# A change to a kernel

A Trainium2 kernel in raw Bass. Each change is traced through the code before it is run; then its result is given, and at the end why.

## The inputs

From the reference program:

~~~python
D_MODEL = 2048
BATCH = 1
SEQ = 256
DEPTH = 1
CHUNK = 64
D_MIX = D_MODEL
HG_WIDTH = D_MIX // 2
HG_EXPAND = 128
HG_HEADS = HG_WIDTH // HG_EXPAND
HG_DK = HG_EXPAND
HG_DV = HG_WIDTH // HG_HEADS
MLA_WIDTH = D_MIX - HG_WIDTH
V_DIM = 128
MLA_HEADS = MLA_WIDTH // V_DIM
QK_NOPE = 128
QK_ROPE = 64
QK_DIM = QK_NOPE + QK_ROPE
Q_LORA = 512
KV_LORA = 512
ROPE_THETA = 10000.0
Q_BLOCK = 128
ATTN_SCALE = QK_DIM ** -0.5
D_FF = ((8 * D_MODEL // 3 + 255) // 256) * 256
NORM_EPS = 1e-6
IN_SIZES = (HG_WIDTH, HG_WIDTH, HG_WIDTH, HG_WIDTH, Q_LORA, KV_LORA, QK_ROPE)
D_IN = sum(IN_SIZES)
IN_SPLITS = tuple(int(v) for v in np.cumsum(IN_SIZES)[:-1])
kernel_name = "hymba_style_hgrn2_mla_swiglu"
_drawn_inputs = setup_inputs
def setup_inputs(seed: int = 0) -> dict:
    key = jax.random.key(seed)
    ks = jax.random.split(key, 17)
    f32 = jnp.float32
    def nrm(k, shape, fan_in):
        return jax.random.normal(k, shape, f32) * (fan_in ** -0.5)
    def gain(k, shape):
        return 1.0 + 0.02 * jax.random.normal(k, shape, f32)
    x = jax.random.normal(ks[0], (BATCH, SEQ, D_MODEL), f32)
    offset = jax.random.randint(ks[1], (BATCH, 1), 0, 4096, dtype=jnp.int32)
    positions = offset + jnp.arange(SEQ, dtype=jnp.int32)[None, :]
    return {
        "x": x,
        "positions": positions,
        "attn_norm_w": gain(ks[2], (DEPTH, D_MODEL)),
        "w_in": nrm(ks[3], (DEPTH, D_MODEL, D_IN), D_MODEL),
        "hgrn_lb": 0.5 * jax.random.normal(ks[4], (DEPTH + 1, HG_HEADS * HG_DK), f32),
        "hgrn_norm_w": gain(ks[5], (DEPTH, HG_DV)),
        "mla_q_norm_w": gain(ks[6], (DEPTH, Q_LORA)),
        "w_uq": nrm(ks[7], (DEPTH, Q_LORA, MLA_HEADS * QK_DIM), Q_LORA),
        "mla_kv_norm_w": gain(ks[8], (DEPTH, KV_LORA)),
        "w_ukv": nrm(ks[9], (DEPTH, KV_LORA, MLA_HEADS * (QK_NOPE + V_DIM)), KV_LORA),
        "q_head_norm_w": gain(ks[10], (DEPTH, QK_DIM)),
        "k_head_norm_w": gain(ks[11], (DEPTH, QK_DIM)),
        "w_out": nrm(ks[12], (DEPTH, D_MIX, D_MODEL), D_MIX),
        "ffn_norm_w": gain(ks[13], (DEPTH, D_MODEL)),
        "w_gate_up": nrm(ks[14], (DEPTH, D_MODEL, 2 * D_FF), D_MODEL),
        "w_down": nrm(ks[15], (DEPTH, D_FF, D_MODEL), D_FF),
    }
def setup_inputs(seed=0):
    import zlib
    import numpy as np
    out = dict(_drawn_inputs(seed))
    spreads = {}
    factors = {'attn_norm_w': 4.244,
     'hgrn_norm_w': 5.691,
     'mla_q_norm_w': 8.0,
     'mla_kv_norm_w': 8.0,
     'q_head_norm_w': 8.0,
     'k_head_norm_w': 8.0,
     'ffn_norm_w': 11.998}
    for name, (base, spread) in spreads.items():
        noise = np.random.default_rng([zlib.crc32(name.encode()), seed]).standard_normal(out[name].shape)
        drawn = base * np.exp(spread * noise) if base else spread * noise
        out[name] = __import__('jax').numpy.asarray(drawn.astype(out[name].dtype))
    for name, factor in factors.items():
        out[name] = (out[name] * factor).astype(out[name].dtype)
    return out
~~~

## The kernel

This version passes the check below. Parts that the changes do not touch are left out, as marked.

~~~python
from contextlib import ExitStack
import numpy as np
import concourse.bass as bass
from concourse import mybir
F32 = mybir.dt.float32
F32R = mybir.dt.float32r
I32 = mybir.dt.int32
ALU = mybir.AluOpType
ACT = mybir.ActivationFunctionType
AX = mybir.AxisListType
P = 128
D = 2048
SEQ = 256
NT = SEQ // P
CHUNK = 64
KT = D // P
HG = 1024
GH = 4
GW = GH * P
LORA = 512
HEADS = 8
NOPE, ROPE = 128, 64
QK = NOPE + ROPE
HALF = ROPE // 2
D_FF = 5632
NB = 512
EPS = 1e-6
SCALE = float(QK) ** -0.5
MASKED = -1e30
LEVELS = 6
RING = 4
LEAD = 3
GRAN = 1024
SIDE = 4
LAT_COLS = (384, 384, 320)
LAT_PIECES = ((0, 0, 384, 0, 0), (1, 0, 128, 0, 384), (1, 128, 256, 1, 0), (2, 0, 256, 1, 256), (2, 256, ROPE, 2, 0))
V_ATTN, V_FFN, V_QN, V_KVN, V_HG, V_ROWS = 0, KT, 2 * KT, 2 * KT + 4, 2 * KT + 8, 2 * KT + 9
def main_blocks():
    def rows(n, first=0):
        return [first + P * k for k in range(n)]
    w, at = [], 4 * HG
    for n, cols in enumerate(LAT_COLS):
        w.append(("lat", n, "w_in", at, cols, rows(KT), 2))
        at += cols
    w.append(("hq", 0, "w_in", 0, GW, rows(KT), 2))
    w.append(("hf", 0, "w_in", HG, GW, rows(KT), 2))
    heavy = [("hi", 0, 2 * HG), ("hg", 0, 3 * HG), ("hq", 1, GW), ("hf", 1, HG + GW)]
    for j in range(HEADS // 2):
        w.append(("uq", j, "w_uq", 2 * QK * j, 2 * QK, rows(LORA // P), 2))
        w.append(("ukv", j, "w_ukv", NB * j, NB, rows(LORA // P), 2))
        kind, g, c0 = heavy[j]
        w.append((kind, g, "w_in", c0, GW, rows(KT), 2))
    w.append(("hi", 1, "w_in", 2 * HG + GW, GW, rows(KT), 2))
    w.append(("hg", 1, "w_in", 3 * HG + GW, GW, rows(KT), 2))
    w += [("out1", c, "w_out", NB * c, NB, rows(8, HG) + rows(4), 2) for c in range(4)]
    w += [("out2", c, "w_out", NB * c, NB, rows(4, GW), 2) for c in range(4)]
    return w
BLOCKS = main_blocks()
GRANULES = [(b, k, blk[6]) for b, blk in enumerate(BLOCKS) for k in range(0, len(blk[5]), blk[6])]
G0 = len(GRANULES)
END = {blk[:2]: 1 + max(g for g, x in enumerate(GRANULES) if x[0] == b) for b, blk in enumerate(BLOCKS)}
BLOCK_OF = {blk[:2]: b for b, blk in enumerate(BLOCKS)}
NFF = D_FF // NB
GU = 2 * KT // 2
DOWN_KT = D_FF // P
DN = DOWN_KT // 2
G1 = G0 + NFF * GU
def schedule():
    s = [(-LEAD, ("vec", 0))] + [(j - LEAD, ("x", j)) for j in range(8)]
    s += [(5, ("r1a",)), (6, ("r1b",)), (7, ("vec", 1))]
    s += [(END[("lat", n)], ("lat_in", n)) for n in range(3)]
    for i in range(2):
        e = END[("lat", i + 1)]
        s += [(e + 1, ("lat_a", i)), (e + 2, ("lat_b", i)), (e + 4, ("lat_t", i, 0)), (e + 4, ("lat_t", i, 1))]
    s += [(10, ("angles",)), (11, ("sines",)), (13, ("lb_a", 0)), (14, ("lb_b", 0))]
    s += [(e + 1, ("kr_a",)), (e + 3, ("kr_b",))]
    for j in range(HEADS // 2):
        e = END[("uq", j)]
        s += [(e, ("q_a", j)), (e + 1, ("q_b", j)), (e + 3, ("q_t", j))]
        e = END[("ukv", j)]
        s += [(e, ("k_a", j)), (e + 1, ("k_b", j)), (e + 3, ("k_t", j))]
        for h in (2 * j, 2 * j + 1):
            p = e + 5 + 3 * (h % 2)
            s += [(p, ("scores", h)), (p + 1, ("softmax", h)), (p + 3, ("probs_t", h)), (p + 5, ("attend", h))]
    for g in range(2):
        e = END[("hf", g)]
        s += [(END[("hq", g)], ("hq", g)), (e, ("hf_a", g)), (e + 1, ("hf_b", g))]
        s += [(e + 2, ("turn", g, 0, t)) for t in range(NT)]
        s += [(e + 3, ("turn", g, n, t)) for n in (1, 2) for t in range(NT)]
        p = e + 5
        s += [(p, ("pairs", g, 0))]
        for l in range(1, LEVELS + 1):
            s += [(p, ("lev_a", g, l)), (p + 1, ("lev_b", g, l)), (p + 3, ("pairs", g, l))]
            p += 3 - (g and l % 2)
        s += [(p + 1, ("join_a", g)), (p + 2, ("join_b", g)), (p + 4, ("join7", g)), (p + 5, ("join_c", g)),
              (p + 7, ("join8", g))]
        if not g:
            s += [(p + 9, ("lb_a", 1)), (p + 10, ("lb_b", 1))]
        s += [(END[("hi", g)], ("hi", g)), (END[("hg", g)], ("hg", g))]
        p = max(p + 9, END[("hg", g)] + 2)
        s += [(p, ("o_a", g)), (p + 1, ("o_b", g))]
        p = max(p + 4, END[("ukv", HEADS // 2 - 1)])
        s += [(p, ("o_t", g, 0)), (p, ("o_t", g, 1))]
    for c in range(4):
        s += [(END[("out1", c)], ("out1", c))]
        e = END[("out2", c)]
        s += [(e, ("out2", c)), (e + 2, ("x2", c, 0)), (e + 2, ("x2", c, 1))]
    e = END[("out2", 3)]
    s += [(e + 3, ("r2a",)), (e + 4, ("r2b",))]
    return sorted(s, key=lambda x: x[0])
SCHEDULE = schedule()
MT = [(k + 8) % 12 for k in range(12)]
def loads(g):
    return g // RING + 1
def steps_at(position):
    return [step for p, step in SCHEDULE if p == position]
def side_uses(step):
    kind = step[0]
    if kind in ("x", "x2", "lat_t", "o_t"):
        return [(step, "dve")]
    if kind in ("vec", "turn", "probs_t", "join7", "join8"):
        return [(step, "act")]
    if kind in ("q_t", "k_t"):
        return [(step + (0,), "act"), (step + (1,), "act")]
    if kind in ("pairs", "o_a"):
        return [(step + (t,), "dve") for t in range(NT)]
    if kind in ("scores", "attend"):
        return [(step, "dve")]
    return []
USES = [u for _, step in SCHEDULE for u in side_uses(step)]
USE = {key: n for n, (key, _) in enumerate(USES)}
GIVEN, _given = {}, {"act": 0, "dve": 0}
for _, _step in SCHEDULE:
    if _step[0] != "o_a":
        for _key, _engine in side_uses(("o_a", _step[1]) if _step[0] == "o_b" else _step):
            _given[_engine] += 1
            GIVEN[USE[_key]] = _given[_engine]
SPLITS = [step for _, step in SCHEDULE if step[0] in ("x", "x2", "lat_t", "o_t", "attend")]
SPLIT = {step: n for n, step in enumerate(SPLITS)}
RMS = [step for _, step in SCHEDULE if step[0] in ("r1a", "lat_a", "q_a", "k_a", "o_a", "r2a")]
def squares_of(step):
    return {"r1a": 8, "lat_a": 2, "kr_a": 2, "q_a": 4, "k_a": 4, "o_a": NT * GH, "out2": NT}.get(step[0], 0)
SQUARES = {}
for _, _step in SCHEDULE:
    SQUARES[_step] = sum(squares_of(s) for s in SQUARES) + squares_of(_step)
def split_needed(g):
    b, k, n = GRANULES[g]
    kind, i = BLOCKS[b][:2]
    if (kind, i) == ("lat", 0):
        return SPLIT[("x", k // 2)] + 1
    if kind == "uq":
        return SPLIT[("lat_t", 0, 1)] + 1
    if kind == "ukv":
        return SPLIT[("lat_t", 1, 1)] + 1
    if kind == "out1":
        return max(SPLIT[("attend", HEADS - 1)], SPLIT[("o_t", 0, 1)]) + 1
    if kind == "out2":
        return SPLIT[("o_t", 1, 1)] + 1
    return SPLIT[("x", 7)] + 1
def hybrid_layer(nc, x, positions, attn_norm_w, w_in, hgrn_lb, hgrn_norm_w, mla_q_norm_w, w_uq, mla_kv_norm_w,
                 w_ukv, q_head_norm_w, k_head_norm_w, w_out, ffn_norm_w, w_gate_up, w_down, out):
    weights = {"w_in": w_in[0], "w_uq": w_uq[0], "w_ukv": w_ukv[0], "w_out": w_out[0]}
    w_gu = w_gate_up[0]
    w_dn = w_down[0]
    x_v = x[0].rearrange("(t p) d -> p t d", p=P)
    out_v = out[0].rearrange("(t p) d -> p t d", p=P)
    with ExitStack() as ctx:
        def sb(name, shape, dt=F32, where=ctx):
            return where.enter_context(nc.sbuf_tensor(name, shape, dt))
        def sem(name):
            return ctx.enter_context(nc.semaphore(name))
        raw = sb("raw", [P, RING, GRAN])
        w_hi = sb("w_hi", [P, RING, GRAN], F32R)
        w_lo = sb("w_lo", [P, RING, GRAN], F32R)
        hT_hi = sb("hT_hi", [P, KT, SEQ], F32R)
        hT_lo = sb("hT_lo", [P, KT, SEQ], F32R)
        X = sb("X", [P, NT, D])
        ident = sb("ident", [P, P])
        vec_cols = sb("vec_cols", [P, V_ROWS])
        junk = sb("junk", [P, QK])
        stat = sb("stat", [P, 72])
        r_in = stat[:, 0:2]
        r_ffn = stat[:, 2:4]
        sumsq = stat[:, 4:12]
        std = stat[:, 12:20]
        inv = stat[:, 20:28]
        sumsq_kr = stat[:, 28:30]
# ... lines 188 to 195 left out
        def mb(name, shape, dt=F32):
            return sb(name, shape, dt, mix)
        mT_hi = mb("mT_hi", [P, 12, SEQ], F32R)
        mT_lo = mb("mT_lo", [P, 12, SEQ], F32R)
        lat = mb("lat", [P, NT, LORA])
        stage = mb("stage", [P, 2, NT, 2, QK])
        stage_r = mb("stage_r", [P, 2, NT, 2, ROPE])
        rot = mb("rot", [P, 4, NT, 2, HALF])
        qTr = mb("qTr", [P, HEADS // 2, SEQ])
        kTr = mb("kTr", [P, HEADS // 2, SEQ])
        val = mb("val", [P, NT, HEADS, P])
# ... lines 207 to 223 left out
        hq = lat
# ... lines 225 to 231 left out
        E = mb("E", [P, 2, GH * SEQ])
# ... lines 233 to 245 left out
        main = [[ctx.enter_context(nc.psum_tensor(f"main{p}{t}", [P, NB], F32)) for t in range(NT)] for p in range(2)]
        side = [ctx.enter_context(nc.psum_tensor(f"side{n}", [P, NB], F32)) for n in range(SIDE)]
# ... lines 248 to 263 left out
        s_dchain = sem("s_dchain")
        s_lat = sem("s_lat")
        s_sq = sem("s_sq")
        s_mean = sem("s_mean")
        s_std = sem("s_std")
        s_inv = sem("s_inv")
# ... lines 270 to 289 left out
        FF = len(BLOCKS)
        DOWN = FF + 2 * NFF
        PG, PU = FF % 2, (FF + 1) % 2
        def taken(b):
            return NT * (b // 2 + 1)
        def bank(n):
            return side[n % SIDE]
        N_SMALL = 7
        N_IDENT = 2
        N_CONST = 2 + 3 + 1 + 3 * LEVELS + 1 + 2 + HALF
        @block.sync
        def _(sp):
            def slot_free(g):
                sp.wait_ge(s_hi, g - RING + 1)
                sp.wait_ge(s_lo, g - RING + 1)
            def load_x(c):
                sp.dma_start(X[:, :, c * NB:(c + 1) * NB], x_v[:, :, c * NB:(c + 1) * NB]).then_inc(s_x[c], 16)
            sp.dma_start(vec_rows[0:KT, :], attn_norm_w.rearrange("a (k p) -> (a k) p", p=P)).then_inc(s_attn, 16)
            load_x(0)
            for g, (b, k, n) in enumerate(GRANULES):
# ... lines 310 to 313 left out
                dst = raw[:, g % RING, 0:n * cols].rearrange("p (k c) -> p k c", k=n)
                sp.dma_start(dst, src).then_inc(s_raw[g % RING], 16)
                if g < 3:
                    load_x(g + 1)
# ... lines 318 to 340 left out
        def _(pool):
            made = [0]
            def done(ins):
                made[0] += 1
                ins.then_inc(s_const, 1)
            def settle():
                pool.wait_ge(s_const, made[0])
            done(pool.memset(ident[:, :], 0.0))
            settle()
            done(pool.affine_select(out=ident[:, :], in_=ident[:, :], compare_op=ALU.not_equal, fill=1.0, base=0,
                                    pattern=[[-1, P]], channel_multiplier=1))
            pool.dma_start(lb[:, :, :], hgrn_lb[:, 0:GW].partition_broadcast(P)).then_inc(s_lbin, 16)
            done(pool.memset(mask_add[:, :], 0.0))
            settle()
# ... lines 355 to 381 left out
            pool.wait_ge(s_side, USE[("join8", 0)] + 1)
            pool.dma_start(lb[:, :, :], hgrn_lb[:, GW:2 * GW].partition_broadcast(P)).then_inc(s_lbin, 16)
            pool.wait_ge(s_side, USE[("scores", HEADS - 1)] + 1)
            pool.dma_start(X[:, :, :], x_v).then_inc(s_xagain, 16)
        @block.scalar
        def _(act):
            activation = nc.scalar.activation
            copy = nc.scalar.copy
            def convert(slot, load, g, n=GRAN):
                act.wait_ge(s_raw[slot], 16 * load)
                if not isinstance(g, int) or g >= RING:
                    act.wait_ge(s_used, g - RING + 1)
                copy(w_hi[:, slot, 0:n], raw[:, slot, 0:n]).then_inc(s_hi, 1)
            def block_banks(kind, i):
                act.wait_ge(s_used, END[(kind, i)])
                b = BLOCK_OF[(kind, i)]
                return main[b % 2], s_taken[b % 2]
            def filled(key):
                act.wait_ge(s_side, USE[key] + 1)
                return bank(USE[key])
            n_squares = [0]
            def square(src, total, **kw):
                if n_squares[0]:
                    act.wait_ge(s_sq, n_squares[0])
                n_squares[0] += 1
                n = src.shape[-1]
                activation((junk if n <= QK else wide_junk)[:, 0:n], src, ACT.Square, accum_out=total, **kw).then_inc(s_sq, 1)
            def sums_free(step):
                if RMS.index(step):
                    act.wait_ge(s_mean, RMS.index(step))
            def root(step, n):
                i = RMS.index(step)
                act.wait_ge(s_mean, i + 1)
                activation(guess[:, 0:n], std[:, 0:n], ACT.Ln).then_inc(s_std, 1)
                act.wait_ge(s_std, 2 * i + 1)
                activation(guess[:, 0:n], guess[:, 0:n], ACT.Exp, scale=-0.5).then_inc(s_std, 1)
            def table(name="natural_log_exp_and_others"):
                nc.scalar.preload_act_table_set(name)
            def split_hi(parts):
                for dst, src, col in parts:
                    if col is None:
                        ins = copy(dst, src)
                    else:
                        ins = activation(dst, src, ACT.Copy, scale=vec_cols[:, col:col + 1])
                ins.then_inc(s_thi, 1)
            def small_loads():
                rows = ((V_FFN, ffn_norm_w), (V_QN, mla_q_norm_w), (V_KVN, mla_kv_norm_w), (V_HG, hgrn_norm_w))
                for r, w in rows:
                    v = w.rearrange("a (k p) -> (a k) p", p=P)
                    act.dma_start(more_rows[r - KT:r - KT + v.shape[0], :], v).then_inc(s_small, 16)
                act.dma_start(pos_i[:, :], positions[0].rearrange("(t p) -> p t", p=P),
                              allow_slow_non_contiguous=True).then_inc(s_small, 16)
                act.dma_start(qw_row[:, :], q_head_norm_w[0].partition_broadcast(P)).then_inc(s_small, 16)
                act.dma_start(kw_row[:, :], k_head_norm_w[0].partition_broadcast(P)).then_inc(s_small, 16)
            def step(s):
                kind, a = s[0], s[1:]
                if kind == "vec":
                    lo, hi = ((0, KT), (KT, V_ROWS))[a[0]]
                    copy(vec_cols[:, lo:hi], filled(s)[:, 0:hi - lo]).then_inc(s_given["act"], 1)
                    act.wait_ge(s_given["act"], GIVEN[USE[s]])
                elif kind == "x":
# ... lines 443 to 497 left out
                elif kind == "softmax":
                    h, b = a[0], a[0] % 2
                    act.wait_ge(s_top, h + 1)
                    for t, (lo, hi) in enumerate(((0, P), (P, 3 * P))):
                        activation(probs[:, b, lo:hi], probs[:, b, lo:hi], ACT.Exp, scale=SCALE,
                                   bias=shift[:, 2 * b + t:2 * b + t + 1],
                                   accum_out=total_p[:, 2 * b + t:2 * b + t + 1]).then_inc(s_exp, 1)
                elif kind == "probs_t":
                    copy(probsT[:, a[0] % 2, :], filled(s)[:, 0:3 * P]).then_inc(s_given["act"], 1)
                elif kind == "attend":
                    split_hi([(mT_hi[:, MT[a[0]], :], filled(s)[:, 0:SEQ], None)])
                elif kind in ("hq", "hf_a", "hi", "hg"):
                    ps, read = block_banks(kind[:2], a[0])
                    dst, fn = {"hq": (hq, ACT.Silu), "hf_a": (hlf, ACT.Sigmoid), "hi": (hv, ACT.Copy),
                               "hg": (hgate, ACT.Silu)}[kind]
                    if kind == "hq" and not a[0]:
                        act.wait_ge(s_side, USE[("lat_t", 0, 1)] + 1)
                    if a[0] and kind == "hg":
                        act.wait_ge(s_given["dve"], GIVEN[USE[("o_a", 0, NT - 1)]])
                    for t in range(NT):
                        activation(dst[:, t, :], ps[t][:, :], fn, scale=r_in[:, t:t + 1]).then_inc(read, 1)
                    table("natural_log" if kind == "hf_a" else "natural_log_exp_and_others")
                elif kind == "hf_b":
                    act.wait_ge(s_f, a[0] + 1)
                    activation(hlf[:, :, :], hlf[:, :, :], ACT.Ln).then_inc(s_logf, 1)
                    table()
                elif kind == "turn":
                    g, n, t = a
                    if g:
# ... lines 527 to 532 left out
                    v = E[:, l % 2, :].rearrange("p (n two h) -> p n two h", two=2, h=1 << (l - 1))
                    activation(v[:, :, 0, :], v[:, :, 0, :], ACT.Exp, scale=-1.0)
                    activation(v[:, :, 1, :], v[:, :, 1, :], ACT.Exp).then_inc(s_dec, 1)
                elif kind == "join_b":
                    act.wait_ge(s_arg, (LEVELS + 1) * (a[0] + 1))
                    activation(E[:, 0, :], E[:, 0, :], ACT.Exp, scale=-1.0)
                    activation(E[:, 1, :], hbT[:, :, :].rearrange("p h t -> p (h t)"), ACT.Exp)
                    ends = hbT[:, :, :].rearrange("p h (c t) -> p h c t", t=CHUNK)[:, :, :, CHUNK - 1]
                    activation(chunk_decay[:, :, :], ends, ACT.Exp).then_inc(s_dec, 1)
                elif kind == "join7":
                    src = filled(s)[0:CHUNK, :].rearrange("p (h t c) -> p h t c", h=GH, t=2)
                    copy(hS[0:CHUNK, :, 0:2, CHUNK:P], src).then_inc(s_given["act"], 1)
                elif kind == "join8":
                    copy(hS[:, :, 2, :], filled(s)[:, :].rearrange("p (h t) -> p h t", h=GH))\
                        .then_inc(s_given["act"], 1)
                elif kind == "o_a":
                    sums_free(s)
                    for t in range(NT):
                        ps = filled(s + (t,))
                        for h in range(GH):
                            square(ps[:, h * P:(h + 1) * P], sumsq[:, GH * t + h:GH * t + h + 1])
                elif kind == "o_b":
                    root(("o_a",) + a, NT * GH)
                elif kind == "o_t":
                    g, j = a
                    dst, k = (hT_hi, 12 + 2 * j) if g else (mT_hi, MT[HEADS + 2 * j])
                    split_hi([(dst[:, k:k + 2, :], filled(s)[:, :].rearrange("p (k t) -> p k t", k=2), V_HG)])
                elif kind == "out2":
                    c = a[0]
                    b = BLOCK_OF[s]
                    act.wait_ge(s_taken[b % 2], taken(b))
                    for t in range(NT):
                        square(X[:, t, c * NB:(c + 1) * NB], sumsq_x[:, 4 * t + c:4 * t + c + 1])
                elif kind == "x2":
                    ps, k = filled(s), 4 * a[0] + 2 * a[1]
                    split_hi([(hT_hi[:, k + n, :], ps[:, n * SEQ:(n + 1) * SEQ], V_FFN + k + n) for n in range(2)])
                elif kind == "r2b":
                    root(("r2a",), NT)
            def silu(i):
                act.wait_ge(s_used, G0 + KT // 2 + GU * i)
                for t in range(NT):
                    activation(gate[:, t, :], main[PG][t][:, :], ACT.Silu, scale=r_ffn[:, t:t + 1])\
                        .then_inc(s_taken[PG], 1)
            def split_hidden(i):
                for u in range(2):
                    act.wait_ge(s_turned, 2 * i + u + 1)
                    copy(aT_hi[:, bass.ds(4 * i + 2 * u, 2), :],
                         side[u][:, :].rearrange("p (k t) -> p k t", k=2)).then_inc(s_ahi, 1)
            table("natural_log_exp_and_others")
            for g in range(-LEAD, G0):
                n = g + LEAD
                convert(n % RING, loads(n), n, granule_size(n))
                for s in steps_at(g):
                    step(s)
            for j in range(GU):
                n = G0 + j + LEAD
                convert(n % RING, loads(n), n)
                for s in steps_at(G0 + j):
                    step(s)
                if j == KT // 2:
                    act.wait_ge(s_inv, len(RMS))
                    silu(0)
            with act.Fori(1, NFF) as i:
                for j in range(GU):
                    n = G0 + j + LEAD
                    convert(n % RING, loads(n) + (GU // RING) * i, n + GU * i)
                    if j == 3:
                        split_hidden(i - 1)
                    if j == KT // 2:
                        act.wait_ge(s_taken[PU], taken(FF + 1) + NT * (i - 1))
                        silu(i)
# ... lines 604 to 607 left out
        def _(dve):
            tt, ts, stt = nc.vector.tensor_tensor, nc.vector.tensor_scalar, nc.vector.scalar_tensor_tensor
            chain = [0]
            def link(ins):
                chain[0] += 1
                ins.then_inc(s_dchain, 1)
                dve.wait_ge(s_dchain, chain[0])
            def convert(slot, g, n=GRAN):
                dve.wait_ge(s_hi, g + 1)
                tt(w_lo[:, slot, 0:n], raw[:, slot, 0:n], w_hi[:, slot, 0:n].bitcast(F32), ALU.subtract)\
                    .then_inc(s_lo, 1)
            def block_banks(kind, i):
                dve.wait_ge(s_used, END[(kind, i)])
                b = BLOCK_OF[(kind, i)]
                return main[b % 2], s_taken[b % 2]
            def filled(key):
                dve.wait_ge(s_side, USE[key] + 1)
                return bank(USE[key])
            def split_lo(s, parts):
                dve.wait_ge(s_thi, SPLIT[s] + 1)
                for dst, src, hi, col in parts:
                    if col is None:
                        ins = tt(dst, src, hi.bitcast(F32), ALU.subtract)
                    else:
                        ins = stt(out=dst, in0=src, scalar=vec_cols[:, col:col + 1], in1=hi.bitcast(F32),
                                  op0=ALU.mult, op1=ALU.subtract)
                ins.then_inc(s_tlo, 1)
                dve.wait_ge(s_tlo, SPLIT[s] + 1)
                dve.sem_inc(s_given["dve"], 1)
            def mean(n, width):
                ts(std[:, 0:n], std[:, 0:n], 1.0 / width, EPS, ALU.mult, ALU.add).then_inc(s_mean, 1)
            def sums(s):
                dve.wait_ge(s_sq, SQUARES[s])
            def reciprocal(s, dst, n):
                dve.wait_ge(s_std, 2 * (RMS.index(s) + 1))
                y, e = guess[:, 0:n], polish[:, 0:n]
                link(tt(e, y, y, ALU.mult))
                link(tt(e, e, std[:, 0:n], ALU.mult))
                link(ts(e, e, -0.5, 1.5, ALU.mult, ALU.add))
                tt(dst, y, e, ALU.mult).then_inc(s_inv, 1)
                dve.wait_ge(s_inv, RMS.index(s) + 1)
            def rotate(dst, src):
                n = src.shape[2]
                a, b = src[:, :, :, 0:HALF], src[:, :, :, HALF:ROPE]
                sin = sincos[:, 0, :, :].unsqueeze(2).to_broadcast([P, NT, n, HALF])
                cos = sincos[:, 1, :, :].unsqueeze(2).to_broadcast([P, NT, n, HALF])
                r = [rot[:, m, :, 0:n, :] for m in range(4)]
                tt(r[0], a, cos, ALU.mult)
                tt(r[1], b, sin, ALU.mult)
                tt(r[2], a, sin, ALU.mult)
                link(tt(r[3], b, cos, ALU.mult))
                tt(dst[:, :, :, 0:HALF], r[0], r[1], ALU.subtract)
                return tt(dst[:, :, :, HALF:ROPE], r[2], r[3], ALU.add)
            def angles():
                dve.wait_ge(s_small, 16 * N_SMALL)
                dve.wait_ge(s_const, N_CONST)
                link(nc.vector.tensor_copy(pos_f[:, :], pos_i[:, :]))
                for t in range(NT):
                    for f in range(2):
                        ins = ts(sincos[:, f, t, :], freq[:, :], pos_f[:, t:t + 1], None, ALU.mult)
                link(ins)
                to_int = 1.5 * 2.0 ** 23
                far = 4096.0
                for f, quarter in ((0, 0.0), (1, 0.25)):
                    ins = ts(turns[:, f, :, :], sincos[:, f, :, :], 1.0 / (2.0 * np.pi), quarter, ALU.mult, ALU.add)
                link(ins)
                link(ts(turns[:, :, :, :], turns[:, :, :, :], to_int, to_int, ALU.add, ALU.subtract))
                link(ts(turns_hi[:, :, :, :], turns[:, :, :, :], 1.0 / far, to_int, ALU.mult, ALU.add))
                link(ts(turns_hi[:, :, :, :], turns_hi[:, :, :, :], to_int, far, ALU.subtract, ALU.mult))
                link(tt(turns[:, :, :, :], turns[:, :, :, :], turns_hi[:, :, :, :], ALU.subtract))
                two_pi = 2.0 * np.pi
                c1 = np.floor(two_pi * 2 ** 9) / 2 ** 9
                c2 = np.floor((two_pi - c1) * 2 ** 21) / 2 ** 21
                c3 = two_pi - c1 - c2
                for c in (c1, c2, c3):
                    for n in (turns_hi, turns):
                        flat = [v[:, :, :, :].rearrange("p f t h -> p (f t h)") for v in (sincos, n)]
                        link(stt(out=flat[0], in0=flat[1], scalar=-float(c), in1=flat[0], op0=ALU.mult, op1=ALU.add))
                link(ts(sincos[:, 1, :, :], sincos[:, 1, :, :], float(np.pi / 2), None, ALU.add))
                pi = 3.1415925
                ts(sincos[:, :, :, :], sincos[:, :, :, :], pi, -pi, ALU.min, ALU.max).then_inc(s_angle, 1)
            def step(s):
                kind, a = s[0], s[1:]
                if kind == "x":
                    ps, k = filled(s), 2 * a[0]
                    split_lo(s, [(hT_lo[:, k + n, :], ps[:, n * SEQ:(n + 1) * SEQ], hT_hi[:, k + n, :],
                                  V_ATTN + k + n) for n in range(2)])
                elif kind in ("r1a", "r2a"):
                    src = sumsq if kind == "r1a" else sumsq_x
                    sums(s)
                    link(nc.vector.tensor_reduce(std[:, 0:NT], src[:, :].rearrange("p (t c) -> p t c", t=NT), AX.X,
                                                 ALU.add))
                    mean(NT, D)
                elif kind == "r1b":
                    reciprocal(("r1a",), r_in[:, :], NT)
                elif kind == "r2b":
                    reciprocal(("r2a",), r_ffn[:, :], NT)
                elif kind == "angles":
                    angles()
                elif kind == "lat_a":
                    sums(s)
                    ts(std[:, 0:NT], sumsq[:, 0:NT], 1.0 / LORA, EPS, ALU.mult, ALU.add).then_inc(s_mean, 1)
                elif kind == "lat_in":
                    ps, read = block_banks("lat", a[0])
# ... lines 712 to 717 left out
                elif kind == "lat_b":
                    reciprocal(("lat_a",) + a, inv[:, 0:NT], NT)
                    for t in range(NT):
                        v = latents[a[0]][:, t, :]
                        ts(v, v, inv[:, t:t + 1], None, ALU.mult).then_inc(s_lat, 1)
                elif kind == "lat_t":
                    i, j = a
# ... lines 725 to 739 left out
                elif kind == "lb_b":
                    dve.wait_ge(s_lbexp, a[0] + 1)
                    link(tt(lb_tmp[:, :], lb[:, 0, :], lb[:, 1, :], ALU.add))
                    link(nc.vector.reciprocal(lb_tmp[:, :], lb_tmp[:, :]))
                    link(tt(lb[:, 0, :], lb[:, 0, :], lb_tmp[:, :], ALU.mult))
                    link(ts(lb[:, 1, :], lb[:, 0, :], -1.0, 1.0, ALU.mult, ALU.add))
                    link(ts(lb[:, 0, :], lb[:, 0, :], 1e-19, None, ALU.max))
                elif kind == "q_a":
                    sums(s)
                    ts(std[:, 0:4], sumsq[:, 0:4], 1.0 / QK, EPS, ALU.mult, ALU.add).then_inc(s_mean, 1)
                elif kind == "k_a":
                    sums(s)
                    link(tt(std[:, 0:4].rearrange("p (t h) -> p t h", t=NT),
                            sumsq[:, 0:4].rearrange("p (t h) -> p t h", t=NT),
                            sumsq_kr[:, :].unsqueeze(2).to_broadcast([P, NT, 2]), ALU.add))
                    mean(4, QK)
                elif kind in ("q_b", "k_b"):
                    j, b = a[0], int(kind == "k_b")
                    ps, read = block_banks("uq" if kind == "q_b" else "ukv", j)
                    reciprocal((kind[0] + "_a",) + a, inv[:, 0:4], 4)
                    if j:
                        dve.wait_ge(s_side, USE[(kind[0] + "_t", j - 1, 1)] + 1)
                    if kind == "q_b":
                        for t in range(NT):
                            for h in range(2):
                                ins = stt(out=stage[:, b, t, h, :], in0=ps[t][:, h * QK:(h + 1) * QK],
                                          scalar=inv[:, 2 * t + h:2 * t + h + 1], in1=qw_row[:, :],
                                          op0=ALU.mult, op1=ALU.mult)
                            ins.then_inc(read, 1)
                        dve.wait_ge(read, taken(BLOCK_OF[("uq", j)]))
                        rotate(stage_r[:, b, :, :, :], stage[:, b, :, :, NOPE:QK]).then_inc(s_stage, 1)
                    else:
                        dve.wait_ge(s_val, NT * (j + 1))
                        for t in range(NT):
                            for h in range(2):
                                at = h * (NOPE + P)
                                ins = stt(out=stage[:, b, t, h, 0:NOPE], in0=ps[t][:, at:at + NOPE],
                                          scalar=inv[:, 2 * t + h:2 * t + h + 1], in1=kw_row[:, 0:NOPE],
                                          op0=ALU.mult, op1=ALU.mult)
                            ins.then_inc(read, 1)
                        for t in range(NT):
                            for h in range(2):
                                ins = ts(stage_r[:, b, t, h, :], kr[:, t, :], inv[:, 2 * t + h:2 * t + h + 1], None,
                                         ALU.mult)
                        ins.then_inc(s_stage, 1)
                elif kind == "scores":
                    h, b = a[0], a[0] % 2
                    ps = filled(s)
                    if h >= 2:
                        dve.wait_ge(s_side, USE[("probs_t", h - 2)] + 1)
                    for t, (lo, hi) in enumerate(((0, P), (P, 3 * P))):
                        ins = nc.vector.tensor_tensor_reduce(
                            out=probs[:, b, lo:hi], in0=ps[:, lo:hi], in1=mask_add[:, 2 * P - (hi - lo):2 * P], scale=1.0,
                            scalar=-3.0e38, op0=ALU.add, op1=ALU.max, accum_out=top[:, 2 * b + t:2 * b + t + 1])
                    ins.then_inc(s_given["dve"], 1)
                    dve.wait_ge(s_given["dve"], GIVEN[USE[s]])
                    ts(shift[:, 2 * b:2 * b + 2], top[:, 2 * b:2 * b + 2], -SCALE, None, ALU.mult).then_inc(s_top, 1)
                elif kind == "softmax":
                    h, b = a[0], a[0] % 2
                    dve.wait_ge(s_exp, NT * (h + 1))
                    link(nc.vector.reciprocal(inv_p[:, 2 * b:2 * b + 2], total_p[:, 2 * b:2 * b + 2]))
                    for t, (lo, hi) in enumerate(((0, P), (P, 3 * P))):
                        ins = ts(probs[:, b, lo:hi], probs[:, b, lo:hi], inv_p[:, 2 * b + t:2 * b + t + 1], None,
                                 ALU.mult)
                    ins.then_inc(s_prob, 1)
                elif kind == "attend":
                    k = 4 + a[0]
                    split_lo(s, [(mT_lo[:, MT[a[0]], :], filled(s)[:, 0:SEQ], mT_hi[:, MT[a[0]], :], None)])
                elif kind == "hf_a":
                    g = a[0]
                    b = BLOCK_OF[("hf", g)]
                    dve.wait_ge(s_taken[b % 2], taken(b))
                    if g:
                        dve.wait_ge(s_side, USE[("turn", 0, 1, NT - 1)] + 1)
                    wide = [lb[:, n, :].unsqueeze(1).to_broadcast([P, NT, GW]) for n in range(2)]
                    link(tt(hlf[:, :, :], hlf[:, :, :], wide[1], ALU.mult))
                    tt(hlf[:, :, :], hlf[:, :, :], wide[0], ALU.add).then_inc(s_lbused, 1)
                    dve.wait_ge(s_lbused, g + 1)
                    ts(hk[:, :, :], hlf[:, :, :], -1.0, 1.0, ALU.mult, ALU.add).then_inc(s_f, 1)
                elif kind == "lev_a":
                    g, l = a
                    dve.wait_ge(s_given["act"], GIVEN[USE[("turn", g, 2, NT - 1)]])
                    if l > 2:
                        dve.wait_ge(s_side, USE[("pairs", g, l - 2, NT - 1)] + 1)
                    elif g:
                        dve.wait_ge(s_side, USE[("o_t", g - 1, 1)] + 1)
                    h = 1 << (l - 1)
                    n = GH * SEQ // (2 * h)
                    b_ = hbT[:, :, :].rearrange("p a t -> p (a t)").rearrange("p (n w) -> p n w", w=2 * h)
                    mid = b_[:, :, h - 1:h].to_broadcast([P, n, 2 * h])
                    tt(E[:, l % 2, :].rearrange("p (n w) -> p n w", w=2 * h), b_, mid, ALU.subtract)\
                        .then_inc(s_arg, 1)
                elif kind == "lev_b":
                    g, l = a
# ... lines 834 to 839 left out
                elif kind == "pairs":
                    g, l = a
                    mask = (ident[:, :] if l == 0 else masks[:, l - 1, :]).bitcast(I32)
                    for t in range(NT):
                        ps = filled(s + (t,))
# ... lines 845 to 870 left out
                elif kind == "o_a":
                    sums(s)
                    ts(std[:, 0:NT * GH], sumsq[:, 0:NT * GH], 1.0 / P, EPS, ALU.mult, ALU.add).then_inc(s_mean, 1)
                elif kind == "o_b":
                    g = a[0]
# ... lines 876 to 891 left out
                elif kind in ("out1", "out2"):
# ... lines 893 to 899 left out
                    for t in range(NT):
                        v = X[:, t, c * NB:(c + 1) * NB]
                        tt(v, v, ps[t][:, :], ALU.add).then_inc(read, 1)
                elif kind == "x2":
                    ps, k = filled(s), 4 * a[0] + 2 * a[1]
                    split_lo(s, [(hT_lo[:, k + n, :], ps[:, n * SEQ:(n + 1) * SEQ], hT_hi[:, k + n, :],
                                  V_FFN + k + n) for n in range(2)])
            def multiply_gate(i):
                dve.wait_ge(s_used, G0 + GU + GU * i)
                dve.wait_ge(s_taken[PG], taken(FF) + NT * i)
                for t in range(NT):
                    stt(out=hidden[:, t, :], in0=main[PU][t][:, :], scalar=r_ffn[:, t:t + 1], in1=gate[:, t, :],
                        op0=ALU.mult, op1=ALU.mult).then_inc(s_taken[PU], 1)
            def split_hidden(i):
                for u in range(2):
                    dve.wait_ge(s_ahi, 2 * i + u + 1)
                    at = bass.ds(4 * i + 2 * u, 2)
                    tt(aT_lo[:, at, :], side[u][:, :].rearrange("p (k t) -> p k t", k=2),
                       aT_hi[:, at, :].bitcast(F32), ALU.subtract).then_inc(s_alo, 1)
            def add_down(d):
                b = DOWN + d
                dve.wait_ge(s_used, G1 + DN * (d + 1))
                for t in range(NT):
                    v = X[:, t, d * NB:(d + 1) * NB]
                    tt(v, v, main[b % 2][t][:, :], ALU.add).then_inc(s_taken[b % 2], 1)
            for g in range(-LEAD, G0):
                n = g + LEAD
# ... lines 927 to 952 left out
        def _(pe):
# ... lines 954 to 968 left out
            def use(key):
                n = USE[key]
                if n >= SIDE:
                    pe.wait_ge(s_given[USES[n - SIDE][1]], GIVEN[n - SIDE])
                return bank(n)
            def given(key):
                pe.wait_ge(s_given["act"], GIVEN[USE[key]])
            def turn_x(s, k, where=X):
                ps = use(s)
                for n in range(2):
                    for t in range(NT):
                        at = n * SEQ + t * P
                        m = transpose(ps[:, at:at + P], where[:, t, (k + n) * P:(k + n + 1) * P], ident[:, :])
                m.then_inc(s_side, 1)
            def step(s):
                kind, a = s[0], s[1:]
                if kind == "vec":
# ... lines 986 to 1046 left out
                elif kind == "turn":
# ... lines 1048 to 1051 left out
                    else:
                        pe.wait_ge(s_f if n == 1 else s_logf, g + 1)
                    ps = use(s)
                    for h in range(GH):
# ... lines 1056 to 1107 left out
                elif kind == "o_t":
                    g, j = a
                    pe.wait_ge(s_given["dve"], GIVEN[USE[("o_a", g, NT - 1)]])
                    turn_x(s, 2 * j, E[:, 0, :].rearrange("p (t c) -> p t c", t=NT))
            def lhs_of(kind, ks):
                if kind == "ukv":
                    return mT_hi, mT_lo, [4 + k for k in ks]
                if kind == "out1":
                    return mT_hi, mT_lo, [MT[k] for k in ks]
                if kind == "out2":
                    return hT_hi, hT_lo, [12 + k for k in ks]
                return (mT_hi, mT_lo, ks) if kind == "uq" else (hT_hi, hT_lo, ks)
# ... lines 1120 to 1131 left out
            def turn_hidden(i):
                pe.wait_ge(s_taken[PU], taken(FF + 1) + NT * i)
                for u in range(2):
                    for n in range(2):
                        for t in range(NT):
                            at = n * SEQ + t * P
                            m = transpose(side[u][:, at:at + P], hidden[:, t, (2 * u + n) * P:(2 * u + n + 1) * P],
                                          ident[:, :])
                    m.then_inc(s_turned, 1)
            def gate_and_up(i, first=False):
                for j in range(GU):
                    g = G0 + j
                    if first:
                        for s in steps_at(g):
                            step(s)
                        pe.wait_ge(s_tlo, SPLIT[("x2",) + divmod(min(j, 7), 2)] + 1)
                    elif j == 3:
                        turn_hidden(i - 1)
# ... lines 1150 to 1168 left out
def granule_size(g):
    if g >= G0:
        return GRAN
    b, _, n = GRANULES[g]
    return n * BLOCKS[b][4]
_INS = ["x", "positions", "attn_norm_w", "w_in", "hgrn_lb", "hgrn_norm_w", "mla_q_norm_w", "w_uq", "mla_kv_norm_w",
        "w_ukv", "q_head_norm_w", "k_head_norm_w", "w_out", "ffn_norm_w", "w_gate_up", "w_down"]
def kernel(**inputs):
# ... lines 1177 to 1180 left out
    for name in _INS:
        a = np.ascontiguousarray(inputs[name])
        arrays[f"in_{name}"] = a
        args.append(nc.dram_tensor(f"in_{name}", a.shape, mybir.dt.from_np(a.dtype), kind="ExternalInput").ap())
    args.append(nc.dram_tensor("out_0", (1, SEQ, D), F32, kind="ExternalOutput").ap())
# ... lines 1186 to 1189 left out
~~~

## The check

Each version is built for the chip and then run in the instruction-level simulator with its race detector on. The run must end, and the outputs must be finite and agree with the reference within bounds. A version can fail by a data race, a semaphore race, a deadlock, NaN or inf, wrong values, a read of memory that it has not written, or a refusal by the build. The simulator fills memory that was never written with NaN and refuses most reads of bytes that still belong to an earlier tile.

## Change 1, to the kernel above

~~~diff
--- before.py
+++ after.py
@@ -35,6 +35,7 @@
 LAT_COLS = (384, 384, 320)
 LAT_PIECES = ((0, 0, 384, 0, 0), (1, 0, 128, 0, 384), (1, 128, 256, 1, 0), (2, 0, 256, 1, 256), (2, 256, ROPE, 2, 0))
 V_ATTN, V_FFN, V_QN, V_KVN, V_HG, V_ROWS = 0, KT, 2 * KT, 2 * KT + 4, 2 * KT + 8, 2 * KT + 9
+ORDER = "hq0 uq0 hf0 ukv0 hi0 uq1 hg0 ukv1 hq1 uq2 ukv2 hf1 uq3 ukv3 hi1 hg1"
 def main_blocks():
     def rows(n, first=0):
         return [first + P * k for k in range(n)]
@@ -42,16 +43,15 @@
     for n, cols in enumerate(LAT_COLS):
         w.append(("lat", n, "w_in", at, cols, rows(KT), 2))
         at += cols
-    w.append(("hq", 0, "w_in", 0, GW, rows(KT), 2))
-    w.append(("hf", 0, "w_in", HG, GW, rows(KT), 2))
-    heavy = [("hi", 0, 2 * HG), ("hg", 0, 3 * HG), ("hq", 1, GW), ("hf", 1, HG + GW)]
-    for j in range(HEADS // 2):
-        w.append(("uq", j, "w_uq", 2 * QK * j, 2 * QK, rows(LORA // P), 2))
-        w.append(("ukv", j, "w_ukv", NB * j, NB, rows(LORA // P), 2))
-        kind, g, c0 = heavy[j]
-        w.append((kind, g, "w_in", c0, GW, rows(KT), 2))
-    w.append(("hi", 1, "w_in", 2 * HG + GW, GW, rows(KT), 2))
-    w.append(("hg", 1, "w_in", 3 * HG + GW, GW, rows(KT), 2))
+    first = {"hq": 0, "hf": HG, "hi": 2 * HG, "hg": 3 * HG}
+    for name in ORDER.split():
+        kind, n = name[:-1], int(name[-1])
+        if kind == "uq":
+            w.append((kind, n, "w_uq", 2 * QK * n, 2 * QK, rows(LORA // P), 2))
+        elif kind == "ukv":
+            w.append((kind, n, "w_ukv", NB * n, NB, rows(LORA // P), 2))
+        else:
+            w.append((kind, n, "w_in", first[kind] + GW * n, GW, rows(KT), 2))
     w += [("out1", c, "w_out", NB * c, NB, rows(8, HG) + rows(4), 2) for c in range(4)]
     w += [("out2", c, "w_out", NB * c, NB, rows(4, GW), 2) for c in range(4)]
     return w
@@ -72,7 +72,7 @@
     for i in range(2):
         e = END[("lat", i + 1)]
         s += [(e + 1, ("lat_a", i)), (e + 2, ("lat_b", i)), (e + 4, ("lat_t", i, 0)), (e + 4, ("lat_t", i, 1))]
-    s += [(10, ("angles",)), (11, ("sines",)), (13, ("lb_a", 0)), (14, ("lb_b", 0))]
+    s += [(10, ("angles",)), (11, ("sines",)), (e + 10, ("lb_a", 0)), (e + 12, ("lb_b", 0))]
     s += [(e + 1, ("kr_a",)), (e + 3, ("kr_b",))]
     for j in range(HEADS // 2):
         e = END[("uq", j)]
@@ -84,10 +84,9 @@
             s += [(p, ("scores", h)), (p + 1, ("softmax", h)), (p + 3, ("probs_t", h)), (p + 5, ("attend", h))]
     for g in range(2):
         e = END[("hf", g)]
-        s += [(END[("hq", g)], ("hq", g)), (e, ("hf_a", g)), (e + 1, ("hf_b", g))]
-        s += [(e + 2, ("turn", g, 0, t)) for t in range(NT)]
-        s += [(e + 3, ("turn", g, n, t)) for n in (1, 2) for t in range(NT)]
-        p = e + 5
+        s += [(END[("hq", g)], ("hq", g)), (e, ("hf_a", g)), (e + 2, ("hf_b", g))]
+        s += [(e + 2 + n, ("turn", g, n, t)) for n in range(3) for t in range(NT)]
+        p = e + 6
         s += [(p, ("pairs", g, 0))]
         for l in range(1, LEVELS + 1):
             s += [(p, ("lev_a", g, l)), (p + 1, ("lev_b", g, l)), (p + 3, ("pairs", g, l))]
@@ -95,16 +94,15 @@
         s += [(p + 1, ("join_a", g)), (p + 2, ("join_b", g)), (p + 4, ("join7", g)), (p + 5, ("join_c", g)),
               (p + 7, ("join8", g))]
         if not g:
-            s += [(p + 9, ("lb_a", 1)), (p + 10, ("lb_b", 1))]
+            s += [(p + 11, ("lb_a", 1)), (p + 13, ("lb_b", 1))]
         s += [(END[("hi", g)], ("hi", g)), (END[("hg", g)], ("hg", g))]
-        p = max(p + 9, END[("hg", g)] + 2)
+        p = max(p + 9, END[("hg", g)] + 2, END[("ukv", 2)] + 2)
         s += [(p, ("o_a", g)), (p + 1, ("o_b", g))]
         p = max(p + 4, END[("ukv", HEADS // 2 - 1)])
         s += [(p, ("o_t", g, 0)), (p, ("o_t", g, 1))]
     for c in range(4):
-        s += [(END[("out1", c)], ("out1", c))]
-        e = END[("out2", c)]
-        s += [(e, ("out2", c)), (e + 2, ("x2", c, 0)), (e + 2, ("x2", c, 1))]
+        s += [(END[("out1", c)], ("out1", c)), (END[("out2", c)], ("out2", c)), (END[("out2", c)] + 1, ("sq2", c))]
+    s += [(END[("out2", c)] + 2, ("x2", c, n)) for c in range(4) for n in range(2)]
     e = END[("out2", 3)]
     s += [(e + 3, ("r2a",)), (e + 4, ("r2b",))]
     return sorted(s, key=lambda x: x[0])
@@ -139,7 +137,7 @@
 SPLIT = {step: n for n, step in enumerate(SPLITS)}
 RMS = [step for _, step in SCHEDULE if step[0] in ("r1a", "lat_a", "q_a", "k_a", "o_a", "r2a")]
 def squares_of(step):
-    return {"r1a": 8, "lat_a": 2, "kr_a": 2, "q_a": 4, "k_a": 4, "o_a": NT * GH, "out2": NT}.get(step[0], 0)
+    return {"r1a": 8, "lat_a": 2, "kr_a": 2, "q_a": 4, "k_a": 4, "o_a": NT * GH, "sq2": NT}.get(step[0], 0)
 SQUARES = {}
 for _, _step in SCHEDULE:
     SQUARES[_step] = sum(squares_of(s) for s in SQUARES) + squares_of(_step)
@@ -557,9 +555,9 @@
                     g, j = a
                     dst, k = (hT_hi, 12 + 2 * j) if g else (mT_hi, MT[HEADS + 2 * j])
                     split_hi([(dst[:, k:k + 2, :], filled(s)[:, :].rearrange("p (k t) -> p k t", k=2), V_HG)])
-                elif kind == "out2":
+                elif kind == "sq2":
                     c = a[0]
-                    b = BLOCK_OF[s]
+                    b = BLOCK_OF[("out2", c)]
                     act.wait_ge(s_taken[b % 2], taken(b))
                     for t in range(NT):
                         square(X[:, t, c * NB:(c + 1) * NB], sumsq_x[:, 4 * t + c:4 * t + c + 1])
@@ -642,9 +640,8 @@
                 dve.wait_ge(s_std, 2 * (RMS.index(s) + 1))
                 y, e = guess[:, 0:n], polish[:, 0:n]
                 link(tt(e, y, y, ALU.mult))
-                link(tt(e, e, std[:, 0:n], ALU.mult))
-                link(ts(e, e, -0.5, 1.5, ALU.mult, ALU.add))
-                tt(dst, y, e, ALU.mult).then_inc(s_inv, 1)
+                link(stt(out=e, in0=e, scalar=-0.5, in1=std[:, 0:n], op0=ALU.mult, op1=ALU.mult))
+                stt(out=dst, in0=e, scalar=1.5, in1=y, op0=ALU.add, op1=ALU.mult).then_inc(s_inv, 1)
                 dve.wait_ge(s_inv, RMS.index(s) + 1)
             def rotate(dst, src):
                 n = src.shape[2]
@@ -803,7 +800,6 @@
                                  ALU.mult)
                     ins.then_inc(s_prob, 1)
                 elif kind == "attend":
-                    k = 4 + a[0]
                     split_lo(s, [(mT_lo[:, MT[a[0]], :], filled(s)[:, 0:SEQ], mT_hi[:, MT[a[0]], :], None)])
                 elif kind == "hf_a":
                     g = a[0]
~~~

### Trace

1. Hunks, in diff order.
 - `ORDER`/`main_blocks`: the same 16 middle blocks, reordered; this changes `BLOCK_OF` parity (banks `main[b % 2]`, `s_taken`), `END` and the raw slots.
 - `lb_a/lb_b 0` move to `e + 10`, `e + 12`.
 - `hf_b` moves to e+2, turns to e+2..e+4, the pairs start to e+6.
 - `lb_a/lb_b 1` move to p+11, p+13; `o_a` gains a bound `END[("ukv", 2)] + 2`.
 - The squares of `out2` become step `sq2`, one position later; `x2` is listed in its own loop.
 - `reciprocal` uses two `stt` in place of `tt`, `ts`, `tt`.
 - An unused `k` goes.

2. Positions. Three lat blocks end at 8, 16, 24. Then hq0 32, uq0 34, hf0 42, ukv0 44, hi0 52, uq1 54, hg0 62, ukv1 64, hq1 72, uq2 74, ukv2 76, hf1 84, uq3 86, ukv3 88, hi1 96, hg1 104. out1 ends at 110..128, out2 at 130, 132, 134, 136. G0=136 and 27 blocks, both as before. Weight columns: hf1 = HG+GW, hi1 = 2·HG+GW, hg1 = 3·HG+GW, the old values.

3. Does parity break the banks? hq0 is b3, uq0 b4, hf0 b5, ukv0 b6, hi0 b7, uq1 b8, hg0 b9, ukv1 b10, hq1 b11, uq2 b12, ukv2 b13, hf1 b14, uq3 b15, ukv3 b16. `taken(b)` is NT per block of one parity, and each visible consumer adds NT. Tightest reuse: hf1 starts at 76 on uq2's banks, released by `q_b` at 75. At 75 the vector engine converts granule 78, for which ScalarE needs `s_used` >= 75, that is granules 0..74. PE, held before granule 76, has finished 75, so no cycle. hi1 starts at 88 on uq3's banks, released at 87; hf0 starts at 34 on hq0's, released at 32. The PE bank wait itself is left out, but it is written per block number.

4. Does `lb` arrive before use? In that line `e` still holds `END[("lat", 2)]` = 24, since the `i` loop ends with i=1. So `lb_a` is at 34, `lb_b` at 36, and `hf_a 0` reads `lb` at 42 in the same vector stream. For g=0, p starts at 48, six levels of 3 give 66, join8 is at 73, `lb_a 1` at 77, `lb_b 1` at 79, `hf_a 1` at 84. The Pool reload waits `USE[("join8", 0)] + 1`, which PE reaches at 73, after the g=0 use of `lb`. Closed. Any aliasing of `lb_tmp` is in left-out lines.

5. Norm scratch `std`, `guess`, `inv`, `sumsq` is shared. Can an `_a` fall between another `_a` and its `_b`? Pairs: lat 17/18, 25/26; q 34/35, 54/55, 74/75, 86/87; k 44/45, 64/65, 76/77, 88/89; o 78/79 and 114/115; r2 139/140. None interleave: the new bound puts `o_a 0` at max(75, 64, 78) = 78, past `k_b 2` at 77. `sums_free` waits `s_mean` before `sumsq` is rewritten, and `root` waits `s_mean`, which follows the previous reciprocal.

6. Side banks. `o_a` gives its two banks back only at `o_b`. Would PE need them at position 78? Uses at 78: the two of `o_a 0` only (attend 3 is at 77). At 79 `k_t 2` takes the next two banks, needing those before `o_a`. The following use is scores 4 at 81, after `o_b` at 79. For g=1 nothing else sits at 114 or 115. Every other use is given back at its own position q, whose conversion needs only granules below q, so wraparound cannot cycle.

7. mT reuse. `MT` puts heads 4..7 into slots 0..3, which uq reads. Attend 4 is at 81+5 = 86 and uq3's last granule is 85. `split_hi` waits for `s_side` of that fill, issued by PE after uq3's matmuls; the Trainium skill's TensorE page states that matmuls start and complete in program order. Heads 0..3 use slots 8..11. `o_t 0` writes 4..7 at max(82, 88) = 88, after ukv3's last granule 87. `o_t 1` writes hT 12.. at 118, after hg1 ends at 104; out2 begins at 128 and waits for its split.

8. Forget path. ScalarE at 44: `k_a`, `hf_b`, then turn copies. PE turn n=1 at 45 waits `s_f` (vector, 42); n=2 at 46 waits `s_logf` (44). `lev_a` at 48 waits `GIVEN` of turn 2. For g=1: `hf_a` 84, `hf_b` 86, turns 86/87/88, p=90. At 88 the order is `o_t 0` then turn(1,2), because the g=0 entries are appended first. `lev_a(1,1)` waits `o_t(0,1)`, filled at 88. Levels start at 90, 92, 95, 97, 100, 102; `lev_a 3` at 95 waits pairs 1 at 93, `lev_a 4` at 97 waits pairs 2 at 95. Closed. The g=1 turn waits are partly left out; o_a 0 at 78 is well before 86.

9. Table set. Between `hf_a` and `hf_b` of g=1, softmax 5 at 85 uses Exp after `table("natural_log")`. Could it read the wrong set? The ScalarE page says that a pass of the compiler back end puts a load before every activation that needs one. The cost is a table switch, not a value.

10. `hq` is `lat`: hq0 at 32 waits `lat_t(0,1)` (20). hq1 at 72 follows ScalarE's own copies of turn(0,0) at 44, which waited for PE's reads. hlf at 84 follows turn(0,2). hk waits turn(0,1). hv at 96 follows `o_a 0`, whose fill ScalarE waited on. hg1 keeps its wait. q and k turns: `q_t 2` at 77 follows scores 3 at 72, `q_t 3` at 89 and `k_t 3` at 91 follow scores 5 at 84, so even a ring by pair would hold.

11. `X`. The reload waits scores 7 (96); out1 first adds at 110. `sq2` at 131, 133, 135, 137 waits `s_taken[b % 2] >= taken(b)` with b = 23..26, a count reached only after the vector add of that chunk. No later silu increment can stand in, as it comes after on ScalarE itself. `SQUARES[("r2a",)]` counts `sq2`, all before 139. `x2 3` is at 138, after out2's last read of hT 12..15 at 135. PE's first gate granule j=6 at 142 wants x2(3,0), available. `x2` keeps its (c,n) order, so `SPLIT` agrees with the gate waits. No visible step branch catches `sq2` wrongly.

12. `reciprocal`. Old: y·(1.5 − 0.5·y²·std). New: e = (y²·−0.5)·std, then (e+1.5)·y: equal apart from rounding. The in-place e has one address per element, `link` orders each write before its read, and all operands are [P, n] SBUF from partition 0.

13. Weighing. No fault follows from the printed lines. The riskiest access is attend 4's write of mT slot 0 at the very position uq3 ends, closed by `filled(s)` behind in-order matmuls; next is `o_a 0` beside `k_b 2`, closed by the added bound of 78. What remains is aliasing and waits in left-out lines. The forecast is a pass.

Verdict before the run: it passes the check (chance of passing: 84 in 100).

### Result

The version passed the check.

## Why change 1 passed

A near version failed with a data race:

~~~text
RaceCondition: Single-core race (core 0)
WRITE(stat) without proper synchronization with prior op READ(stat) which is Activation instruction #239, but this WRITE is only synchronized with Activation instructions through #238.
Prior Instruction I-1660 : ACT Activation wait:S[s_mean]>=9 out=[dt.float32@stat_set+54:[[72, 128], [1, 8]]] in=[dt.float32@stat_set+12:[[72, 128], [1, 8]], 0, 1, 0] func=ActivationFunctionType.Ln  update:S[s_std]++1
Current Instruction I-3142 : DVE TensorTensor wait:S[s_sq]>=46 out=[dt.float32@stat_set+12:[[72, 128], [1, 4]]] in=[dt.float32@stat_set+4:[[72, 128], [1, 4]], dt.float32@stat_set+28:[[72, 128], [1, 2], [0, 2]]] op=AluOpType.add  update:S[s_dchain]++1
~~~

From that version to this one:

~~~diff
--- before.py
+++ after.py
@@ -97,5 +97,5 @@
             s += [(p + 11, ("lb_a", 1)), (p + 13, ("lb_b", 1))]
         s += [(END[("hi", g)], ("hi", g)), (END[("hg", g)], ("hg", g))]
-        p = max(p + 9, END[("hg", g)] + 2)
+        p = max(p + 9, END[("hg", g)] + 2, END[("ukv", 2)] + 2)
         s += [(p, ("o_a", g)), (p + 1, ("o_b", g))]
         p = max(p + 4, END[("ukv", HEADS // 2 - 1)])
@@ -641,7 +641,6 @@
                 y, e = guess[:, 0:n], polish[:, 0:n]
                 link(tt(e, y, y, ALU.mult))
-                link(tt(e, e, std[:, 0:n], ALU.mult))
-                link(ts(e, e, -0.5, 1.5, ALU.mult, ALU.add))
-                tt(dst, y, e, ALU.mult).then_inc(s_inv, 1)
+                link(stt(out=e, in0=e, scalar=-0.5, in1=std[:, 0:n], op0=ALU.mult, op1=ALU.mult))
+                stt(out=dst, in0=e, scalar=1.5, in1=y, op0=ALU.add, op1=ALU.mult).then_inc(s_inv, 1)
                 dve.wait_ge(s_inv, RMS.index(s) + 1)
             def rotate(dst, src):
~~~

The easiest place to break is the shared norm scratch `std`, now that `ORDER` moves the uq and ukv blocks among the heavy ones. Each `_a` step writes `std`, and its `_b` step reads it through `root` and `reciprocal`. The code's rule is that the next `_a` must come after the previous `_b`, because VectorE's own wait on `s_std` for ScalarE's Ln, `dve.wait_ge(s_std, 2 * (RMS.index(s) + 1))`, is inside `reciprocal`.

Here the term `END[("ukv", 2)] + 2` gives `o_a 0` position max(75, 64, 78) = 78 and `o_b 0` 79, after `k_a 2` at 76 and `k_b 2` at 77.

The near version lacks that term. There `o_a 0` falls at 75 and `o_b 0` at 76, with `k_a 2` also at 76 and appended earlier, so it runs between them. The message fits exactly. I-1660 is an Ln that reads eight columns at stat+12 under `s_mean`>=9, and `o_a 0` is the ninth entry of `RMS`. I-3142 is `k_a`'s add into stat+12 under `s_sq`>=46, which is 42 squares through `o_a 0` plus 4. Nothing makes that write wait for the Ln.

The near diff's other hunk only refactors the reciprocal polish: the algebra is the same, and the first write is still followed by `link`.

The trace in hindsight. Step 5 decided it: it lists every `_a`/`_b` pair except `r1a`/`r1b`, at 5 and 6 before all the others, and finds that the new bound moves `o_a 0` from 75 to 78, past `k_b 2` at 77. That is the hazard the near run shows. Step 13 ranks it second, behind attend 4's write of mT slot 0, although no run shows a fault at attend 4.



Steps 3, 4, 8 and 10 touch left-out lines (the PE bank wait, the aliasing of `lb_tmp`, some turn waits, reuse of the turned q and k), and step 9 relies on the back end's table loads. The pass settles the left-out lines for this simulator run only. A run of this version on the chip: not run.

To carry over. When a schedule of software-pipelined steps is reordered, list the positions of every pair that shares one scratch buffer, including the append order at equal positions, and check that no other pair's first step falls between a pair's two steps.
